# A change to a kernel

A Trainium2 kernel in raw Bass. Each change is traced through the code before it is run; then its result is given, and at the end why.

## The inputs

From the reference program:

~~~python
D_MODEL = 1024
BATCH = 1
SEQ = 256
DEPTH = 2
HEAD_DIM = 64
BLOCK = 128
LRU_WIDTH = D_MODEL // 2
LRU_BLOCKS = 8
LRU_BLOCK = LRU_WIDTH // LRU_BLOCKS
CONV_WIDTH = 4
LRU_C = 8.0
FOX_HEADS = (D_MODEL // 2) // HEAD_DIM
DIL_HEADS = (D_MODEL // 2) // HEAD_DIM
DIL_PATTERN = ((128, 1), (512, 4), (2048, 16))
SWA_Q_HEADS = (D_MODEL // 2) // HEAD_DIM
SWA_KV_HEADS = 2
SWA_WINDOW = 128
MEM_LEN = 256
XA_HEADS = 4
XA_HEAD_DIM = D_MODEL // XA_HEADS
D_FF = 4 * D_MODEL
ROPE_THETA = 10000.0
EPS = 1e-6
N_EVEN = (DEPTH + 1) // 2
N_ODD = DEPTH // 2
FOX_W = FOX_HEADS * HEAD_DIM
DIL_W = DIL_HEADS * HEAD_DIM
SWA_QW = SWA_Q_HEADS * HEAD_DIM
SWA_KW = SWA_KV_HEADS * HEAD_DIM
AB_IN = 2 * LRU_WIDTH + 3 * FOX_W + FOX_HEADS
AB_MIX = LRU_WIDTH + FOX_W
CD_IN = 3 * DIL_W + SWA_QW + 2 * SWA_KW
CD_MIX = DIL_W + SWA_QW
DEPTH_2 = 1
GRID_W = 64
N_Q_HEADS = 8
N_KV_HEADS = 2
ATTN_WIDTH = N_Q_HEADS * HEAD_DIM
KV_WIDTH = N_KV_HEADS * HEAD_DIM
Q_BLOCK = 128
DN_HEADS = 8
def setup_inputs(seed=0):
    out = dict(first_inputs(seed))
    for name, value in second_inputs(seed + 1).items():
        if name != "x":
            out[name + "_2"] = value
    return out
def setup_inputs(seed=0):
    import zlib
    import numpy as np
    out = dict(_drawn_inputs(seed))
    spreads = {}
    factors = {'lru_b_a': 8.0,
     'lru_b_i': 3.425,
     'cd_sink': 8.0,
     'xa_norm': 3.073,
     'b_ada_2': 5.005,
     'norm1_w_2': 3.358,
     'q_norm_w_2': 8.0,
     'k_norm_w_2': 8.0,
     'dn_norm_w_2': 7.719,
     'norm2_w_2': 3.332}
    for name, (base, spread) in spreads.items():
        noise = np.random.default_rng([zlib.crc32(name.encode()), seed]).standard_normal(out[name].shape)
        drawn = base * np.exp(spread * noise) if base else spread * noise
        out[name] = __import__('jax').numpy.asarray(drawn.astype(out[name].dtype))
    for name, factor in factors.items():
        out[name] = (out[name] * factor).astype(out[name].dtype)
    return out
~~~

## The kernel

This version passes the check below. Parts that the changes do not touch are left out, as marked.

~~~python
import math
from contextlib import ExitStack
import numpy as np
import concourse.bass as bass
from concourse import mybir
F32 = mybir.dt.float32
ALU = mybir.AluOpType
ACT = mybir.ActivationFunctionType
AX = mybir.AxisListType
P = 128
S = 256
D = 1024
DC = D // P
TT = S // P
# ... lines 15 to 17 left out
NE = 16
CAP = 2 * S // NE
EG = P // CAP
# ... lines 21 to 24 left out
UNIT = DC * 512
# ... lines 26 to 44 left out
def constants():
    c = np.zeros((P, NCON), np.float32)
    def put(name, a):
        at, n = CONS[name]
        a = np.asarray(a, np.float32).reshape(a.shape[0], -1)
        c[:a.shape[0], at:at + n] = a
    i = np.arange(P)
    put("ident", np.eye(P))
    put("ones", np.ones((P, P)))
    put("ehd", np.arange(16)[None, None, :] == 2 * np.arange(DC)[None, :, None] + (i // HD)[:, None, None])
    def rotation(width):
        m = np.zeros((P, P))
# ... lines 57 to 63 left out
    put("rot1", rotation(64))
    put("rot2", rotation(32))
    s, t = i[:, None], i[None, :]
    put("cum", np.stack([s <= t, s >= t], 1))
    pos = np.arange(S, dtype=np.float32)
    inv = np.float32(10000.0) ** (-np.arange(32, dtype=np.float32) / np.float32(32))
    ang = pos[None, :] * inv[i % 32][:, None]
    put("cos1", np.cos(ang))
    put("sin1", np.sin(ang))
    fr = np.float32(10000.0) ** (-(np.arange(16, dtype=np.float32) * np.float32(2.0) / np.float32(32)))
    where = np.where((i % 64 < 32)[:, None], np.floor(pos / 64)[None, :], (pos % 64)[None, :]).astype(np.float32)
    ang = where * fr[i % 16][:, None]
    put("cos2", np.cos(ang))
    put("sin2", np.sin(ang))
    q = np.arange(S)[:, None]
    k = np.arange(S)[None, :]
    d = q - k
    def blocks(m):
        return m.reshape(2, P, S).transpose(1, 0, 2)
    put("m_fox", blocks(np.where(d >= 0, 0.0, NEG)))
    times = ((d >= 0) & (d <= 128)).astype(int) + ((d >= 0) & (d % 4 == 0)) + ((d >= 0) & (d % 16 == 0))
# ... lines 85 to 91 stand in the diff
ADA_TURN = (2, 3, 4, 6, 7, 8)
ADA_DONE = (6, 8, 10, 14, 16, 16)
def dense_units(a):
    ada_units = {}
# ... lines 96 to 98 left out
    def matrix(w, n=D, c0=0):
        for c in range(c0, c0 + n, 512):
            unit(w, 0, D, c, min(512, c0 + n - c))
    matrix(a["ab_w_in"], 2560)
    matrix(a["ab_w_out"])
    for layer in range(2):
        if layer:
            matrix(a["cd_w_in"], 2048)
            unit(a["cd_w_kv"], 0, D, 0, 384)
            matrix(a["cd_w_out"])
        matrix(a["xa_w_kv"][layer], 2 * D)
        matrix(a["xa_w_q"][layer])
        matrix(a["xa_w_o"][layer])
        for i in range(8):
            unit(a["mlp_w_up"][layer], 0, D, 512 * i, 512)
            if i in ADA_AFTER:
                ada_units[len(units)] = len(ada_units)
                unit(a["w_ada_2"], 0, D, 512 * (len(ada_units) - 1), 512)
        for c in range(0, D, 512):
            for r in range(0, FF, D):
                unit(a["mlp_w_down"][layer], r, D, c, 512)
    for c0 in (1280, 768, 0):
        unit(a["w_in_2"], 0, D, c0, 512)
    unit(a["w_kv_2"], 0, D, 0, 384)
    for c0 in (1792, 2304):
        unit(a["w_in_2"], 0, D, c0, 512)
    gates_at = len(units)
    unit(a["w_in_2"], 0, D, 2848, 512)
    unit(a["w_in_2"], 0, D, 3360, 512)
    for c0 in (3872, 4384):
        unit(a["w_in_2"], 0, D, c0, 512)
    unit(a["w_attn_up_2"], 0, 512, 0, D)
    unit(a["w_dn_up_2"], 0, 512, 0, D)
    matrix(a["w_o_2"])
    return units, ada_units, gates_at
def program(nc, a, out, plan):
    ctx = ExitStack()
    with ctx:
        def sb(name, n):
            return ctx.enter_context(nc.sbuf_tensor(name, [P, n], F32))
        def sem(name):
            return ctx.enter_context(nc.semaphore(name))
        ring = sb("ring", SLOTS * UNIT)
# ... lines 142 to 148 stand in the diff
            if len(shape) == 2:
                return v.rearrange("p (a b) -> p a b", a=shape[0])
            if len(shape) == 3:
                return v.rearrange("p (a b c) -> p a b c", a=shape[0], b=shape[1])
# ... lines 153 to 156 left out
        def con(name, *shape):
            return view(cons, CONS[name][0], *(shape or (CONS[name][1],)))
        ident, ones, eps = con("ident"), con("ones"), con("eps")
        cum, neg = con("cum", 2, P), con("neg", 2, P)
        ehd = con("ehd", DC, 16)
        LATE = CONS["rot1"][0]
        w_f, w_ba, w_rt = view(small_w, 0, DC, 8), view(small_w, 64, DC, 32), view(small_w, 320, DC, NE)
        xT, hT, memT = view(xTt, 0, DC, S), view(hTt, 0, DC, S), view(side, 0, DC, S)
        qT, kT, vt, yT = (view(arena, 2048 * i, *((2, 1024) if i == 2 else (DC, S))) for i in range(4))
        pr2, pr, pT = view(arena, 8192, 4, 2, S), view(arena, 9216, 2, 2, S), view(arena, 10240, 2, 512)
        sq, epsm = view(arena, 8192, DC, S), view(more, 1152, P)
# ... lines 168 to 181 left out
        vh = [view(arena, 11264 + 512 * i, 4, P) for i in range(3)] + [view(more, 0, 4, P)]
        quarters = [more[:, S * i:S * (i + 1)] for i in range(4)]
# ... lines 184 to 186 left out
        cth, dzt = view(arena, 5120, 4, S), view(more, 0, 4, S)
# ... lines 188 to 198 left out
        d_vf, d_vs, d_v2 = view(more, 0, 2, 8, HD), view(arena, 7168, 2, 8, HD), view(arena, 8192, 2, 8, HD)
        osq = view(arena, 8192, 4, S)
        dnT = view(arena, 3072, 4, S)
        h2t, xe = (lru_w_, rtp), (view(hTt, 0, 4, 512), view(arena, 8192, 4, 512))
        rw = [more[0:NE, S * i:S * (i + 1)] for i in range(4)]
        Ph, Pq = view(arena, 10240, 2, 512), view(side, 1024, 2, 2 * P)
        tg, hg = view(side, 0, 2, S), view(side, 512, 2, S)
        hgT, yq, PGq = view(side, 1536, 2, 2, P), view(arena, 11264, 2, S), view(arena, 11776, 2, S)
        sat = [0]
        def small(*shape):
            v = view(sml, sat[0], *shape)
            sat[0] += math.prod(shape)
            return v
        hba, hbi, c4 = small(4), small(4), small(4)
        sp_t = [small(4) for _ in range(4)]
        nmx, den, es, mxr = small(2, 2), small(2, 2), small(2, 2), small(2, 2)
        csil, modc, g1s, g2s, wq8, hgt1 = small(8), small(48), small(8), small(8), small(1), small(8)
        beta, gl, gct, ekd = small(2, NE), small(2, NE), small(2, NE), small(2, NE)
        sp_a = [small(2, NE) for _ in range(4)]
        alog = small(NE)
# ... lines 219 to 224 stand in the diff
        NDENSE = len(units)
        NU = 6
        LSLOT, ASLOT, TSLOT, GSLOT, R0, R1 = ((GATES_AT - SLOTS + i) % SLOTS for i in range(SLOTS))
        slot_of = [u % SLOTS for u in range(GATES_AT)] + [R0, R1, R0, R1, R0, R1, LSLOT, R0]
        d_LT, d_AT, d_TT = (view(ring, i * UNIT, 2, 16, P) for i in (LSLOT, ASLOT, TSLOT))
        def last_in(slot, u):
            before = [v for v in range(u) if slot_of[v] == slot]
# ... lines 232 to 241 left out
        for e in range(NE):
            for j in range(NU):
                units.append((a["w_experts"][NU * e + j], D, 512))
                slot_of.append(ESLOT[(NU * e + j) % len(ESLOT)])
        nth = [slot_of[:u + 1].count(slot_of[u]) for u in range(len(units))]
        sga, sgd = view(ring, GSLOT * UNIT, DC, S), view(ring, GSLOT * UNIT + DC * S, DC, S)
        loaded = [sem(f"slot_loaded{i}") for i in range(SLOTS + 2)]
        filled = [sem(f"bank_filled{i}") for i in range(8)]
        freed = [sem(f"bank_freed{i}") for i in range(8)]
        small_w_in, filler_ready = sem("small_weights_loaded"), sem("filler_rows")
        small_in, late_in, lru_w_in = sem("small_loaded"), sem("constants_loaded"), sem("lru_w_loaded")
        x_in, mem_in, out_sent = sem("x_loaded"), sem("mem_loaded"), sem("out_sent")
        hs_ready = sem("h_scaled")
        vw_ready, vh_ready, vp_ready, v_ready = sem("value_weights_summed"), sem("memory_summed"), sem("value_copied"), sem("values")
        ws_ready, q_copied, q_ready = sem("weights_and_rows_summed"), sem("first_product_copied"), sem("quarters")
        norm_sq, h_ready = sem("norm_squares"), sem("h_ready")
        sum_ready, raw_ready = sem("squares_summed"), sem("raw_rows")
        mn_ready = sem("mem_normed")
        pads, uc_ready, gin_ready, gth_ready = sem("pads_zeroed"), sem("u_convolved"), sem("gelu_inner"), sem("gelu_tanh")
        hb_ready, ly_ready, la_ready = sem("half_biases"), sem("lru_exponent"), sem("lru_decay")
        lw_ready, lx_ready, lru_out = sem("lru_ratio"), sem("lru_root"), sem("lru_out")
        sp_abs, sp_exp, f_ready = sem("softplus_abs"), sem("softplus_exp"), sem("forget_cumulated")
        rot_ready = sem("rotated")
        mx_ready, p_ready, pn_ready, pt_ready = sem("row_max"), sem("probs_raw"), sem("probs_scaled"), sem("probs_turned")
        hid_ready = sem("mlp_squared")
        c_tanh, c_ready, ada_ready = sem("c_tanh"), sem("c_silu"), sem("modulation_rows_summed")
        cin_ready, cv_ready, cvt_ready, cvs_ready = sem("conv_in"), sem("convolved"), sem("conv_tanh"), sem("conv_silu")
        l2_sq, l2_ready = sem("head_squares"), sem("head_normed")
        ba_th, g_ready, gc_ready, gx_ready = sem("beta_tanh"), sem("log_decay"), sem("cumulated"), sem("decay_rate")
        dd_ready, dec_ready, er_ready = sem("decay_diff"), sem("decay_exp"), sem("decay_row_exp")
        kg_ready, kd_ready, ekd_ready, ekx_ready = sem("decayed_kq"), sem("decayed_k_rows"), sem("tile_decay"), sem("tile_exp")
# ... lines 273 to 278 stand in the diff
        dve_step, act_step = sem("dve_step"), sem("act_step")
        blocks_out, blocks_in, inv_out = sem("blocks_stored"), sem("blocks_loaded"), sem("inverses_stored")
        tc_in, tt_in, t64_in = sem("small_inverses_loaded"), sem("diagonals_loaded"), sem("wide_inverses_loaded")
        one_ready, tt_zero, t64_zero, solved = sem("identity"), sem("diagonals_zeroed"), sem("wide_zeroed"), sem("solved")
        inv_ready, s_zero = sem("head_roots_inverted"), sem("states_zeroed")
# ... lines 284 to 292 left out
        for _s, _h in STAGES:
            FIRST_HEAD[_s] = sum(HEADS[s] for s in FIRST_HEAD)
# ... lines 295 to 300 left out
        TOK = (slice(0, P), slice(P, S))
        FEAT = (slice(0, S), slice(S, 2 * S))
        product_done, down_unit, value_unit = {}, {}, {}
        def wide_sum(k):
            return wsum[2][:, k, :] if k < 3 else rs[:, :]
        NORMS = ("ab", "mem", "xa0", "mlp0", "cd", "xa1", "mlp1", "final", "n1", "n2")
        SUMMED = ("mem", "xa0", "mlp0", "cd", "xa1", "mlp1", "final")
        FOLDED = ("mlp0", "cd", "mlp1")
        def raw(k):
# ... lines 310 to 316 left out
        def copied(eng, *names):
            for name in names:
                b, _, use = fillings[name]
                eng.wait_ge(freed[b], use)
# ... lines 321 to 330 left out
        def _(pe):
            at, bank, hs = [0], [0], [0]
            def fill(name, b=None):
                if b is None:
                    b = bank[0]
                    bank[0] = (b + 1) % 4
                if taken[b]:
                    pe.wait_ge(freed[b], taken[b])
                taken[b] += 1
                fillings[name] = (b, None, taken[b])
                return pb[:, b, :]
            def mark(ins, name, complete=True, u=None):
                b, _, use = fillings[name]
                marks[b] += 1
                ins.then_inc(filled[b], 1)
                if complete:
                    fillings[name] = (b, marks[b], use)
                if u is not None:
                    unit_read[u] = (b, marks[b])
# ... lines 350 to 356 left out
            def mm(o, l, r, st, sp):
                return nc.tensor.matmul(o, l, r, start=st, stop=sp)
            def chunk_wait(signal):
                base = hs[0]
                hs[0] += 8
                return lambda k: pe.wait_ge(signal, base + k + 1)
            def columns(tag, rhs, kc=DC, ready=None, middle=None, banks=(None, None), order=None):
                w, u = take()
                nt = w.shape[2] // P
                for b in range(0, nt, 2):
                    ps = fill(f"{tag}{b // 2}", banks[b // 2])
                    for j in range(2):
                        for i, k in enumerate(order or range(kc)):
                            if ready is not None and b == 0 and j == 0:
                                ready(i)
                            last = mm(ps[:, j * S:(j + 1) * S], w[:, k, (b + j) * P:(b + j + 1) * P],
# ... lines 373 to 382 stand in the diff
                pe.wait_ge(sum_ready, SUMMED.index(tag) + 1)
                mark(mm(ps[:, 0:S], ones, squares_[:, 0, :], True, True), f"norm_{tag}")
            def rows(tag, lhs, w, u, c0, n):
                for t in range(TT):
# ... lines 387 to 390 left out
                    mark(last, f"{tag}{t}", u=u if t == TT - 1 else None)
            def twice(tag, w):
                for g in range(2):
                    ps = fill(f"{tag}{g}")
                    for k in range(DC):
                        last = mm(ps[:, 0:S], w[:, k, g * P:(g + 1) * P], hT[:, k, :], k == 0, k == DC - 1)
                    mark(last, f"{tag}{g}")
            def norm(tag, sq=sq):
                ps = fill(f"norm_{tag}")
                for c in range(DC):
                    pe.wait_ge(norm_sq, 8 * NORMS.index(tag) + c + 1)
                    last = mm(ps[:, 0:S], ones, sq[:, c, :], c == 0, c == DC - 1)
                mark(last, f"norm_{tag}")
            gate_unit = [None, None]
            def gates(n, part, parts, b=None):
# ... lines 406 to 410 left out
                for m in range(2 * DC * part // parts, 2 * DC * (part + 1) // parts):
                    j, k = divmod(m, DC)
                    c = 2 * (n % 2) + j
                    last = mm(ps[:, j * S:(j + 1) * S], w[:, k, c * P:(c + 1) * P], hT[:, k, :], k == 0, k == DC - 1)
# ... lines 415 to 573 left out
            def turn_gates(e):
                pe.wait_ge(PG_ready, e + 1)
                ps = fill(f"pg{e}", 2)
                for t in range(TT):
                    last = nc.tensor.transpose(ps[:, t * P:(t + 1) * P], Pq[:, e % 2, t * P:(t + 1) * P], ident)
                mark(last, f"pg{e}")
# ... lines 580 to 597 left out
            def combine(e):
                copied(pe, f"dn{e}", f"pg{e}")
                for c in range(2):
                    for q in range(4):
                        last = nc.tensor.matmul(pb[:, 4 + q, c * S:(c + 1) * S], yq[quad(q), e % 2, c * P:(c + 1) * P],
                                                PGq[quad(q), e % 2, :], start=e == 0 and c == 0, stop=e == NE - 1,
                                                skip_group_check=True)
# ... lines 605 to 611 left out
            ready = chunk_wait(h_ready)
# ... lines 613 to 640 left out
            def cross(layer):
                columns(f"xk{layer}_0_", raw, ready=lambda k: pe.wait_ge(mn_ready, 9 * layer + k + 1), banks=(5, 6))
# ... lines 643 to 670 left out
                ready = chunk_wait(h_ready)
# ... lines 672 to 689 left out
            def mlp(layer):
                raw_columns(f"up{layer}_0_", f"mlp{layer}")
                ready = chunk_wait(h_ready)
# ... lines 693 to 697 left out
                for i in range(8):
# ... lines 699 to 713 left out
                    for n in order:
# ... lines 715 to 717 left out
                        for k in range(4):
                            if side_ == 0 and n < 2 and k % 2 == 0:
                                pe.wait_ge(hid_ready, 16 * layer + 4 * g + 2 * n + k // 2 + 1)
                            last = nc.tensor.matmul(pq[j[0]][:, FEAT[j[1]]], rows_[l](k), cols_[r](k),
                                                    start=g == 0 and k == 0 and n < 4, stop=g == 3 and k == 3,
                                                    skip_group_check=True)
# ... lines 724 to 737 left out
            ready = chunk_wait(h_ready)
# ... lines 739 to 769 left out
            pe.wait_ge(sum_ready, SUMMED.index("final") + 1)
# ... lines 771 to 773 left out
            pe.wait_ge(norm_sq, 8 * NORMS.index("final") + 16)
# ... lines 775 to 777 left out
            ready = chunk_wait(h_ready)
# ... lines 779 to 951 left out
            for b in range(2):
                ps = [fill(f"do{e}{b}", (0, 6)[e] + b) for e in range(2)]
                for c in (2 * b, 2 * b + 1):
                    for t in range(TT):
# ... lines 956 to 958 left out
                            mm(o[e], (d_vf if t == 0 else d_vs)[:, e, 2 * c, :], d_AT[:, 0, 8 * e + 2 * c + t, :], True, False)
                        for e in range(2):
                            mm(o[e], (d_vf if t == 1 else d_vs)[:, e, 2 * c + 1, :], d_AT[:, 1, 8 * e + 2 * c + t, :], False, False)
                        for e in range(2):
# ... lines 963 to 968 stand in the diff
                ps = fill(f"au{b}")
                for j in range(2):
                    for k in range(4):
                        last = mm(ps[:, j * S:(j + 1) * S], w[:, k, (2 * b + j) * P:(2 * b + j + 1) * P], gaT[:, k, :], k == 0, k == 3)
# ... lines 973 to 975 left out
                if b == 1:
                    head_spread("on", range(2), rs[0:16, :], 3, 5)
            pe.wait_ge(dn_ready, 2)
            w, u = take()
            for b in range(4):
                ps = fill(f"du{b}")
                for j in range(2):
                    for k in range(4):
# ... lines 984 to 999 stand in the diff
                    for c in range(4):
                        last = nc.tensor.transpose(ps[:, c * P:(c + 1) * P], hT[:, 4 * i + c, t * P:(t + 1) * P], ident)
                    mark(last, f"h2_{t}{i}")
            pe.wait_ge(aff_ready, 1)
            ps = fill("affT")
# ... lines 1005 to 1019 stand in the diff
                                  Ph[:, t, g * P:(g + 1) * P], t == 0, t == 1)
# ... lines 1021 to 1035 stand in the diff
        def full(eng, name):
            b, m, _ = fillings[name]
            eng.wait_ge(filled[b], m)
            return pb[:, b, :], freed[b]
        def pairs(ps):
            return ps.rearrange("p (a b) -> p a b", a=2)
        def fours(ps):
            return ps.rearrange("p (a b) -> p a b", a=4)
        @block.sync
        def _(sp):
# ... lines 1046 to 1069 left out
            sp.dma_start(xT, a["xT"].rearrange("(c p) t -> p c t", p=P)).then_inc(x_in, 16)
# ... lines 1071 to 1097 left out
            for c in range(4):
                sp.wait_ge(fin_out, c + 1)
                sp.dma_start(out.rearrange("(c p) t -> p c t", p=P)[:, 2 * c:2 * c + 2, :],
                             xT[:, 2 * c:2 * c + 2, :]).then_inc(out_sent, 16)
            sp.wait_ge(out_sent, 64)
        @block.gpsimd
        def _(pool):
# ... lines 1105 to 1108 left out
            for c in range(DC):
                nc.gpsimd.tensor_scalar(raw(c), memT[:, c, :], col("mem_norm1", c), None, ALU.mult).then_inc(mn_ready, 1)
# ... lines 1111 to 1144 left out
        def _(act):
            def fn(o, i, f, **kw):
                return nc.scalar.activation(o, i, f, **kw)
            steps = [0]
            def link(ins):
                steps[0] += 1
                ins.then_inc(act_step, 1)
                act.wait_ge(act_step, steps[0])
            def copy(name, dst, src=lambda ps: ps, scale=1.0):
                ps, free = full(act, name)
                fn(dst, src(ps), ACT.Copy, scale=scale).then_inc(free, 1)
            def squares(src, names=None, signal=None, base=0, dst=sq):
                for c in range(DC):
                    if names is not None:
                        copied(act, names[c])
                    if signal is not None:
                        act.wait_ge(signal, base + c + 1)
                    fn(dst[:, c, :], src[:, c, :], ACT.Square).then_inc(norm_sq, 1)
            def pair_squares(tag):
                for i in range(4):
                    copied(act, f"{tag}{i // 2}_{i % 2}")
                    fn(sq[:, 2 * i:2 * i + 2, :], xT[:, 2 * i:2 * i + 2, :], ACT.Square).then_inc(norm_sq, 2)
            def root(tag):
                ps, free = full(act, f"norm_{tag}")
                fn(rt[:, :], ps[:, 0:S], ACT.Sqrt, scale=1.0 / D, bias=eps).then_inc(free, 1)
                if tag in ("xa0", "cd", "xa1"):
                    fn(warm, eps, ACT.Exp)
            shifted = [0]
            def shift(at):
                for c in range(DC):
                    shifted[0] += 1
                    act.wait_ge(hs_ready, shifted[0])
                    fn(hT[:, c, :], hT[:, c, :], ACT.Identity, bias=modc[:, at + c:at + c + 1]).then_inc(h_ready, 1)
# ... lines 1178 to 1180 left out
            def gates(n):
                ps, free = full(act, f"sg{n // 2}_{n % 2}")
                dst = (sga, sgd)[n // 4]
                fn(dst[:, 2 * (n % 4):2 * (n % 4) + 2, :], pairs(ps), ACT.Tanh, scale=0.5).then_inc(free, 1)
# ... lines 1185 to 1240 left out
            fn(sp_t[1], sp_t[0], ACT.Exp, scale=-1.0).then_inc(sp_exp, 1)
            fn(csil, col("c", 0, 8), ACT.Tanh, scale=0.5).then_inc(c_tanh, 1)
# ... lines 1243 to 1246 left out
            fn(fz[1], fz[0], ACT.Exp, scale=-1.0).then_inc(sp_exp, 1)
# ... lines 1248 to 1250 left out
            for c in range(4):
                ps, free = full(act, f"lr{c}")
                fn(l_r[:, c, :], ps[:, 0:S], ACT.Tanh, scale=0.5, bias=hba[:, c:c + 1])
                fn(l_i[:, c, :], ps[:, S:2 * S], ACT.Tanh, scale=0.5, bias=hbi[:, c:c + 1]).then_inc(free, 1)
            copy("ab_q0", qT[:, 0:2, :], pairs, 0.125)
            act.wait_ge(gin_ready, 1)
            fn(l_g, l_g, ACT.Tanh, scale=math.sqrt(2.0 / math.pi)).then_inc(gth_ready, 1)
# ... lines 1258 to 1262 left out
            fn(l_r, l_r, ACT.Sqrt, scale=0.5).then_inc(lx_ready, 1)
# ... lines 1264 to 1268 left out
            def mem_squares(i):
                if i in (1, 2):
                    act.wait_ge(mem_in, 16)
                    c = 4 * i - 4
                    fn(hT[:, c:c + 4, :], memT[:, c:c + 4, :], ACT.Square).then_inc(norm_sq, 4)
            paired(FOX, lambda c: yT[:, 4 + c, :], mem_squares)
            def cross(layer, added):
# ... lines 1276 to 1283 left out
                for i in range(2):
                    b, m = product_done["value", layer, i, 0]
                    act.wait_ge(filled[b], m)
                    fn(vt[:, 0, 512 * i:512 * i + S], pb[:, b, 0:S], ACT.Copy).then_inc(vp_ready, 1)
# ... lines 1288 to 1290 left out
            def mlp(layer):
# ... lines 1292 to 1296 left out
                for i in range(2):
# ... lines 1298 to 1303 left out
                    for c in FINISHED[4 * i:4 * i + 4]:
                        copied(act, f"dn{layer}_{c // 4}_{c % 4}")
                        if layer == 0:
                            fn(sq[:, c, :], xT[:, c, :], ACT.Square).then_inc(norm_sq, 1)
                        else:
                            fn(sq[:, c, :], xT[:, c, :], ACT.Square)
                            fn(raw(c), xT[:, c, :], ACT.Square, scale=col("final_norm", c)).then_inc(norm_sq, 2)
# ... lines 1311 to 1327 left out
            fn(rt[:, :], ps[:, 0:S], ACT.Sqrt, scale=1.0 / D, bias=eps2).then_inc(free, 1)
            ps, free = full(act, "norm_final")
            fn(raw(1), ps[:, 0:S], ACT.Sqrt, scale=1.0 / D, bias=eps).then_inc(free, 1)
# ... lines 1331 to 1333 left out
            def head_root(tag, dst, scale):
                ps, free = full(act, f"{tag}_sum")
                fn(dst, ps[0:16, 0:S], ACT.Sqrt, scale=scale, bias=eps[0:16, :]).then_inc(free, 1)
            def silu_tanh(g):
                act.wait_ge(cv_ready, 4 * (g + 1))
                fn(cth, cv[:, (4, 0, 8)[g]:(4, 0, 8)[g] + 4, :], ACT.Tanh, scale=0.5).then_inc(cvt_ready, 1)
            ps, _ = full(act, "ba")
            fn(beta, ps[:, 0:64].rearrange("p (t n) -> p t n", t=2)[:, :, 0:NE], ACT.Tanh, scale=0.5).then_inc(ba_th, 1)
# ... lines 1342 to 1345 left out
            fn(sp_a[1], sp_a[0], ACT.Exp, scale=-1.0).then_inc(sp_exp, 1)
            fn(alog, col("a_log", 0, NE), ACT.Exp).then_inc(sp_exp, 1)
# ... lines 1348 to 1368 left out
            fn(ekd, ekd, ACT.Exp).then_inc(ekx_ready, 1)
            for t in range(TT):
                copy(f"av{t}", gv[:, t, :], lambda ps: ps[:, 0:P])
            for h in range(8):
# ... lines 1373 to 1376 left out
                fn(two, two, ACT.Exp).then_inc(dec_ready, 1)
# ... lines 1378 to 1382 left out
                if h in (5, 7):
                    i = h // 2 - 2
                    ps, _ = full(act, f"dz{i}")
                    fn(dzt[:, 2 * i:2 * i + 2, :], pairs(ps), ACT.Tanh, scale=0.5).then_inc(dzt_ready, 1)
# ... lines 1387 to 1392 left out
            for t in range(TT):
                copy(f"tok0{t}", ktok[:, t, :])
            for t in range(TT):
                copy(f"tok1{t}", vtok[:, t, :], scale=0.5)
# ... lines 1397 to 1415 left out
                for e in range(2):
                    copy(f"do{e}{b}", d_o[half(e), 2 * b:2 * b + 2, :], lambda ps: pairs(ps[half(e), :]))
            for r in range(2):
                copied(act, f"do0{r}", f"do1{r}")
# ... lines 1420 to 1445 stand in the diff
        def _(dve):
            V = nc.vector
            steps = [0]
            def link(ins):
                steps[0] += 1
                ins.then_inc(dve_step, 1)
                dve.wait_ge(dve_step, steps[0])
            def invert(tag):
                copied(dve, f"norm_{tag}")
                link(V.reciprocal(rs[:, :], rt[:, :]))
            def by_rstd(n):
                return rs[:, :].unsqueeze(1).broadcast_to([P, n, S])
            def norm(tag, gain, dst=None, signal=None):
                invert(tag)
                for c in range(DC):
                    V.scalar_tensor_tensor((hT if dst is None else dst)[:, c, :], xT[:, c, :], gain(c), rs[:, :],
                                           ALU.mult, ALU.mult).then_inc(h_ready if signal is None else signal, 1)
            def shifted_norm(tag, gain):
                invert(tag)
                for c in range(DC):
                    V.scalar_tensor_tensor(hT[:, c, :], xT[:, c, :], gain[:, c:c + 1], rs[:, :], ALU.mult, ALU.mult
                                           ).then_inc(hs_ready, 1)
            def add(tag, gain=None):
                for i in range(4):
                    name = f"{tag}{i // 2}_{i % 2}"
                    ps, free = full(dve, name)
                    V.tensor_tensor(xT[:, 2 * i:2 * i + 2, :], xT[:, 2 * i:2 * i + 2, :], pairs(ps), ALU.add).then_inc(free, 1)
                    if gain is not None:
                        copied(dve, name)
                        for c in (2 * i, 2 * i + 1):
                            V.tensor_scalar(raw(c), xT[:, c, :], gain(c), None, ALU.mult).then_inc(raw_ready, 1)
            def sum_pairs(tag):
                base = 8 * NORMS.index(tag)
                for i in range(1, 4):
                    dve.wait_ge(norm_sq, base + 2 * i + 2)
                    link(V.tensor_tensor(sq[:, 0:2, :], sq[:, 0:2, :], sq[:, 2 * i:2 * i + 2, :], ALU.add))
                V.tensor_tensor(sq[:, 0, :], sq[:, 0, :], sq[:, 1, :], ALU.add).then_inc(sum_ready, 1)
# ... lines 1483 to 1494 left out
            def paired(items, more_=None):
                for item in items:
                    stage, p = item
                    for e in range(2):
                        n = first(item) + e
                        ps, free = full(dve, f"s{n}")
                        for qb in range(2):
                            nk = P if qb == 0 else S
                            start = col("sink", 2 * p + e) if stage == "swa" else NEG
                            ins = V.tensor_tensor_reduce(
                                out=pr2[:, n % 4, qb, 0:nk], in0=ps[:, qb * S:qb * S + nk],
                                in1=con(CAUSAL[stage], 2, S)[:, qb, 0:nk],
                                scale=1.0, scalar=start, op0=ALU.add, op1=ALU.max, accum_out=mxr[:, e, qb:qb + 1])
                        ins.then_inc(free, 1)
                        copied(dve, f"s{n}")
                        V.tensor_scalar(nmx[:, e, :], mxr[:, e, :], -1.0, None, ALU.mult).then_inc(mx_ready, 1)
# ... lines 1511 to 1523 left out
            def attention(stage, between=None):
                h0, heads = FIRST_HEAD[stage], HEADS[stage]
                def row_max(h):
                    n = h0 + h
                    ps, free = full(dve, f"s{n}")
                    V.tensor_reduce(nmx[:, n % 2, :], pairs(ps), AX.X, ALU.max, negate=True).then_inc(mx_ready, 1)
                def scale(h):
# ... lines 1531 to 1600 left out
            def sum_memory():
                dve.wait_ge(norm_sq, 8 * NORMS.index("mem") + 8)
                link(V.tensor_tensor(hT[:, 0:4, :], hT[:, 0:4, :], hT[:, 4:8, :], ALU.add))
                link(V.tensor_tensor(hT[:, 0:2, :], hT[:, 0:2, :], hT[:, 2:4, :], ALU.add))
                V.tensor_tensor(hT[:, 0, :], hT[:, 0, :], hT[:, 1, :], ALU.add).then_inc(sum_ready, 1)
            paired(FOX, sum_memory)
            invert("mem")
            for c in range(DC):
                V.scalar_tensor_tensor(raw(c), memT[:, c, :], col("mem_norm0", c), rs[:, :], ALU.mult, ALU.mult).then_inc(mn_ready, 1)
# ... lines 1610 to 1621 left out
            def prepare_values(layer, i):
                u, base = value_unit[layer, i], 4 * (2 * layer + i)
# ... lines 1624 to 1631 left out
                def summed(j):
                    dve.wait_ge(vw_ready, base + j)
# ... lines 1634 to 1687 left out
            def modulated(i):
                ps, free = full(dve, f"ada{i}")
                V.tensor_tensor(modc[:, 4 * i:4 * i + 4], ps[:, 0:4], col("b_ada", 4 * i, 4), ALU.add).then_inc(free, 1)
            def mlp(layer, gain=None):
# ... lines 1692 to 1721 left out
                for at, c in enumerate(FINISHED):
# ... lines 1723 to 1727 left out
                    V.tensor_tensor(xT[:, c, :], xT[:, c, :], ps[:, 0:S], ALU.add).then_inc(free, 1)
                    if gain is not None:
                        copied(dve, name)
                        V.tensor_scalar(raw(c), xT[:, c, :], gain(c), None, ALU.mult).then_inc(raw_ready, 1)
# ... lines 1732 to 1787 left out
            def add_both(at):
                c = FINISHED[at]
                dve.wait_ge(norm_sq, 8 * NORMS.index("final") + 2 * at + 2)
# ... lines 1791 to 1796 left out
            def add_square(at):
                c = FINISHED[at]
                dve.wait_ge(norm_sq, 8 * NORMS.index("cd") + at + 1)
# ... lines 1800 to 1830 left out
            for c in range(DC):
                V.scalar_tensor_tensor(hT[:, c, :], xT[:, c, :], gg[:, c:c + 1], rs[:, :], ALU.mult, ALU.mult).then_inc(hs_ready, 1)
# ... lines 1833 to 1835 left out
            dve.wait_ge(hs_ready, 8)
# ... lines 1837 to 1852 left out
            def head_inverse(tag, dst, src_):
                copied(dve, f"{tag}_sum")
                V.reciprocal(dst, src_).then_inc(inv_ready, 1)
# ... lines 1856 to 1968 left out
            def by_beta(v, e):
                return v[:, e, :, :].rearrange("p c d -> p (c d)").unsqueeze(2).broadcast_to([P, 8, HD])
# ... lines 1971 to 1978 left out
                                          ps.rearrange("p (c d x) -> p c d x", d=2, x=HD)[:, :, d, :], ALU.subtract)
                ins.then_inc(free, 1)
            for e in range(2):
                ps, free = full(dve, f"vm{e}")
# ... lines 1983 to 1988 stand in the diff
                o = d_o[:, 2 * r:2 * r + 2, :]
                V.scalar_tensor_tensor(o, o, col("dn_norm"), pairs(ps), ALU.mult, ALU.mult).then_inc(free, 1)
                copied(dve, f"on{r}")
                V.scalar_tensor_tensor(dnT[:, 2 * r:2 * r + 2, :], o, 0.5, dz[:, 2 * r:2 * r + 2, :],
                                       ALU.mult, ALU.mult).then_inc(dn_ready, 1)
            for tag, dst in (("au", sga), ("du", sgd)):
                for b in range(4):
# ... lines 1996 to 2000 left out
                    if tag == "du":
                        copied(dve, f"du{b}", f"au{b}")
                        V.tensor_tensor(sga[:, 2 * b:2 * b + 2, :], sga[:, 2 * b:2 * b + 2, :], z, ALU.add).then_inc(mg_ready, 1)
            for i in range(4):
                ps, free = full(dve, f"wo{i // 2}_{i % 2}")
                for j in range(2):
                    c = 2 * i + j
# ... lines 2008 to 2018 stand in the diff
            ins.then_inc(aff_ready, 1)
            ps, free = full(dve, "affT")
            V.tensor_copy(rw[0], ps[0:NE, 0:S]).then_inc(free, 1)
            copied(dve, "affT")
            for r in range(CAP // 8):
                now = rw[0] if r == 0 else rw[1]
                link(V.max(top8[0:NE, :], now))
# ... lines 2026 to 2043 stand in the diff
                                aff[:, :, e:e + 1].unsqueeze(3).broadcast_to([P, TT, 4, CAP]), ALU.mult).then_inc(PG_ready, 1)
# ... lines 2045 to 2051 stand in the diff
                V.scalar_tensor_tensor(tg[:, e % 2, :], tg[:, e % 2, :], 1.0, ps[:, 0:S], ALU.add, ALU.mult).then_inc(eg_ready, 1)
                dve.wait_ge(eg_ready, e + 1)
                V.scalar_tensor_tensor(hg[:, e % 2, :], tg[:, e % 2, :], 0.5, ps[:, S:2 * S],
                                       ALU.mult, ALU.mult).then_inc(hg_ready, 1)
# ... lines 2056 to 2061 stand in the diff
                for j in range(2):
                    c = 2 * i + j
                    ins = V.scalar_tensor_tensor(xT[:, c, :], ps[:, j * S:(j + 1) * S], modc[:, 40 + c:41 + c], xT[:, c, :],
                                                 ALU.mult, ALU.add)
                ins.then_inc(fin_out, 1)
def kernel(**inputs):
    import concourse.bacc as bacc
    from concourse.bass_utils import run_bass_kernel_spmd
    a = {k: np.asarray(v) for k, v in inputs.items()}
    def as_cols(v):
        return v.reshape(-1, P).T
    def spread(v):
        return np.broadcast_to(v.reshape(1, -1), (P, v.size))
    packed = {
# ... lines 2076 to 2083 left out
        "q_norm": as_cols(np.tile(a["q_norm_w_2"].ravel(), 2)), "k_norm": as_cols(np.tile(a["k_norm_w_2"].ravel(), 2)),
        "dn_norm": as_cols(np.tile(a["dn_norm_w_2"].ravel(), 2)),
        "fox_b": as_cols(np.concatenate([a["fox_b_f"].ravel(), np.zeros(P - 8, np.float32)])),
        "sink": spread(a["cd_sink"]), "a_log": spread(a["a_log_2"]), "dt_bias": spread(a["dt_bias_2"]),
    }
    lru_w = np.zeros((P, 8, P), np.float32)
# ... lines 2090 to 2095 left out
    def grouped(w):
        return np.concatenate([w[:, 0:64], w[:, 0:64], w[:, 64:128], w[:, 64:128], w[:, 128:256]], axis=1)
    arrays = {
        "xT": np.ascontiguousarray(a["x"][0].T), "memT": np.ascontiguousarray(a["mem"][0].T),
        "cols": np.ascontiguousarray(np.concatenate([packed[n] for n in COLS], axis=1)),
# ... lines 2101 to 2129 left out
~~~

## The check

Each version is built for the chip and then run in the instruction-level simulator with its race detector on. The run must end, and the outputs must be finite and agree with the reference within bounds. A version can fail by a data race, a semaphore race, a deadlock, NaN or inf, wrong values, a read of memory that it has not written, or a refusal by the build. The simulator fills memory that was never written with NaN and refuses most reads of bytes that still belong to an earlier tile.

## Change 1, to the kernel above

~~~diff
--- before.py
+++ after.py
@@ -85,7 +85,7 @@
     put("m_dil", blocks(np.where(times > 0, np.log(np.maximum(times, 1)), NEG)))
     put("m_swa", blocks(np.where((d >= 0) & (d <= 127), 0.0, NEG)))
     put("neg", np.stack([np.where(s <= t, 0.0, NEG), np.where(s >= t, 0.0, NEG)], 1))
-    put("slot", np.broadcast_to(np.arange(CAP), (P, CAP)))
+    put("slot", np.broadcast_to(np.arange(1, CAP + 1), (P, CAP)))
     put("eps", np.full((P, 1), EPS))
     return c
 ADA_AFTER = (0, 1, 2, 4, 5, 6)
@@ -142,7 +142,7 @@
         xTt, hTt, side = sb("xT", DC * S), sb("hT", DC * S), sb("side", 2080)
         cols, cons, small_w = sb("cols", NCOL), sb("cons", NCON), sb("small_w", 64 + 256 + 128)
         arena, lru_w_, rtp = sb("arena", 13104), sb("lru_w", 1024), sb("root_pairs", 1024)
-        more, rt, rs, sml = sb("more", 1280), sb("root", S), sb("rstd", S), sb("sml", 760)
+        more, rt, rs, sml = sb("more", 1280), sb("root", S), sb("rstd", S), sb("sml", 820)
         pb = ctx.enter_context(nc.psum_tensor("pb", [P, 8, 512], F32))
         def view(t, at, *shape):
             v = t[:, at:at + math.prod(shape)]
@@ -219,6 +219,7 @@
         betaF, betaS = small(2, 4, 2), small(2, 4, 2)
         aff, selc, raff = small(2, NE), small(2, NE), small(2)
         top8, warm, eps2, gg, spare = small(8), small(1), small(1), small(8), small(4)
+        shifts_rt, logits, root_tok, rstd_tok = small(NE), small(2, NE), small(2), small(2)
         units = [(a["w_dense"][u], *size) for u, size in enumerate(plan[0])]
         ada_units = plan[1]
         GATES_AT = plan[2]
@@ -273,6 +274,7 @@
         dn_ready, dzt_ready = sem("delta_gated"), sem("dz_tanh")
         mg_ready = sem("merged")
         rt_mx, rt_e, aff_ready = sem("router_max"), sem("router_exp"), sem("affinity")
+        rt_root = sem("token_root")
         sel_ready, P_ready, PG_ready = sem("selection"), sem("one_hot"), sem("one_hot_gated")
         eth_ready, eg_ready, hg_ready = sem("expert_tanh"), sem("expert_gate"), sem("expert_hidden")
         fin_out = sem("result_chunks")
@@ -373,10 +375,10 @@
                                       rhs(k) if callable(rhs) else rhs[:, k, :], i == 0, i == kc - 1)
                     mark(last, f"{tag}{b // 2}", u=u if b + 2 >= nt else None)
                     if b == 0 and middle is not None:
-                        norm_of_sum(middle)
+                        middle()
             def raw_columns(tag, norm_tag):
                 base = 8 * FOLDED.index(norm_tag)
-                columns(tag, raw, ready=lambda i: pe.wait_ge(raw_ready, base + i + 1), middle=norm_tag,
+                columns(tag, raw, ready=lambda i: pe.wait_ge(raw_ready, base + i + 1), middle=lambda: norm_of_sum(norm_tag),
                         order=FINISHED if norm_tag == "cd" else None)
             def norm_of_sum(tag, squares_=sq, b=None):
                 ps = fill(f"norm_{tag}", b)
@@ -963,6 +965,11 @@
                             end[e] = mm(o[e], d_S[:, e, 2 * c + d2, :], d_qg[:, 2 * c + d2, :], False, True)
                 for e in range(2):
                     mark(end[e], f"do{e}{b}")
+            pe.wait_ge(hs_ready, 1)
+            ps = fill("shifts_rt", 4)
+            for k in range(DC):
+                last = mm(ps[:, 0:NE], modc[:, 24 + k:25 + k].broadcast_to([P, P]), w_rt[:, k, :], k == 0, k == DC - 1)
+            mark(last, "shifts_rt")
             copied(pe, *outs("gqa"))
             w, u = take()
             for b in range(4):
@@ -984,16 +991,23 @@
                         last = mm(ps[:, j * S:(j + 1) * S], w[:, k, (2 * b + j) * P:(2 * b + j + 1) * P], dnT[:, k, :], k == 0, k == 3)
                 mark(last, f"du{b}", u=u if b == 3 else None)
             columns("wo0_", sga, ready=lambda k: pe.wait_ge(mg_ready, k // 2 + 1))
-            columns("wo1_", sga)
-            norm("n2")
             ready = chunk_wait(h_ready)
-            ps = fill("router")
-            for k in range(DC):
-                ready(k)
-                for t in range(TT):
-                    last = nc.tensor.matmul(ps[:, 16 * t:16 * t + 16], hT[:, k, t * P:(t + 1) * P], w_rt[:, k, :],
-                                            start=k == 0 and t == 0, stop=k == DC - 1, skip_group_check=True)
-            mark(last, "router")
+            def route(chunks):
+                if chunks[0] == 0:
+                    fill("router", 4)
+                for k in chunks:
+                    ready(k)
+                    for t in range(TT):
+                        nc.tensor.matmul(pb[:, 4, 16 * t:16 * t + 16], hT[:, k, TOK[t]], w_rt[:, k, :],
+                                         start=k == 0 and t == 0, stop=k == DC - 1, skip_group_check=True)
+                    pe.wait_ge(norm_sq, 8 * NORMS.index("n2") + k + 1)
+                    for t in range(TT):
+                        last = nc.tensor.matmul(pb[:, 4, 32 + t:33 + t], sq[:, k, TOK[t]], ones[:, 0:1],
+                                                start=False, stop=k == DC - 1, skip_group_check=True)
+                if chunks[-1] == DC - 1:
+                    mark(last, "router")
+            columns("wo1_", sga, middle=lambda: route(range(0, 4)))
+            route(range(4, 8))
             for t in range(TT):
                 for i in range(2):
                     ps = fill(f"h2_{t}{i}")
@@ -1005,15 +1019,19 @@
             for t in range(TT):
                 last = nc.tensor.transpose(ps[0:NE, t * P:(t + 1) * P], aff[:, t, :], ident)
             mark(last, "affT")
+            for q in range(4):
+                fill(f"sum{q}", 4 + q)
+            for i in range(20):
+                nc.tensor.matmul(pb[:, 7, 0:P], ident, ident, start=True, stop=True)
             pe.wait_ge(sel_ready, 1)
             ps = fill("selT")
             for t in range(TT):
                 last = nc.tensor.transpose(ps[:, 16 * t:16 * t + 16], rw[2][:, t * P:(t + 1) * P], ident[0:NE, 0:NE])
             mark(last, "selT")
-            pe.wait_ge(P_ready, 1)
             copied(pe, "h2_00", "h2_01", "h2_10", "h2_11")
             def gather(g, i, b=None):
                 ps = fill(f"xe{g}{i}", b)
+                pe.wait_ge(P_ready, 1 if g == 0 else 2)
                 for c in range(4):
                     for t in range(TT):
                         last = mm(ps[:, c * P:(c + 1) * P], h2t[t][:, (4 * i + c) * P:(4 * i + c + 1) * P],
@@ -1021,15 +1039,13 @@
                 mark(last, f"xe{g}{i}")
             gather(0, 0)
             gather(0, 1)
-            for q in range(4):
-                fill(f"sum{q}", 4 + q)
             for e in range(NE):
-                turn_gates(e)
                 if e % EG == 0:
                     copied(pe, f"xe{e // EG}0", f"xe{e // EG}1")
                 gate_up(e)
                 if e < 6:
                     gather(1 + e // 2, e % 2, 2)
+                turn_gates(e)
                 turn_hidden(e)
                 down(e)
                 combine(e)
@@ -1420,26 +1436,30 @@
                 head_squares(osq[:, 2 * r:2 * r + 2, :], d_o[:, 2 * r:2 * r + 2, :])
             head_root("on", rt[0:16, :], 1.0 / HD)
             squares(xT, residual("wo"))
-            root("n2")
-            shift(24)
+            ps, _ = full(act, "router")
+            fn(root_tok, ps[:, 32:34], ACT.Sqrt, scale=1.0 / D, bias=eps).then_inc(rt_root, 1)
             fn(warm, eps, ACT.Exp)
             act.wait_ge(rt_mx, 1)
-            ps, free = full(act, "router")
             for t in range(TT):
-                ins = fn(aff[:, t, :], ps[:, NE * t:NE * t + NE], ACT.Exp, bias=nmx[:, 0, t:t + 1],
+                ins = fn(aff[:, t, :], logits[:, t, :], ACT.Exp, bias=nmx[:, 0, t:t + 1],
                          accum_out=raff[:, t:t + 1])
-            ins.then_inc(free, 1)
+            ins.then_inc(rt_e, 1)
             for t in range(TT):
                 for i in range(2):
-                    copy(f"h2_{t}{i}", h2t[t][:, 512 * i:512 * (i + 1)])
-            copy("xe00", xe[0][:, :, 0:P], fours)
+                    copy(f"h2_{t}{i}", h2t[t][:, 512 * i:512 * (i + 1)], scale=rstd_tok[:, t:t + 1])
+            def gathered(g, i):
+                ps, free = full(act, f"xe{g}{i}")
+                for c in range(4):
+                    k = 4 * i + c
+                    ins = fn(xe[i][:, c, g * P:(g + 1) * P], ps[:, c * P:(c + 1) * P], ACT.Identity, bias=modc[:, 24 + k:25 + k])
+                ins.then_inc(free, 1)
+            gathered(0, 0)
             for e in range(NE):
-                copy(f"pg{e}", PGq[:, e % 2, :], lambda ps: ps[:, 0:S])
                 ps, _ = full(act, f"gu{e}")
                 fn(tg[:, e % 2, :], ps[:, 0:S], ACT.Tanh, scale=0.5).then_inc(eth_ready, 1)
                 if e < 6:
-                    g, i = 1 + e // 2, e % 2
-                    copy(f"xe{g}{i}", xe[i][:, :, g * P:(g + 1) * P], fours)
+                    gathered(1 + e // 2, e % 2)
+                copy(f"pg{e}", PGq[:, e % 2, :], lambda ps: ps[:, 0:S])
                 copy(f"ht{e}", hgT[:, e % 2, :, :], lambda ps: ps[:, 0:S].rearrange("p (c n) -> p c n", c=2))
                 copy(f"dn{e}", yq[:, e % 2, :], lambda ps: ps[:, 0:S])
         @block.vector
@@ -1983,6 +2003,9 @@
                 V.tensor_tensor(d_vs[:, e, :, :], eights(ps), by_beta(betaS, e), ALU.mult).then_inc(free, 1)
             V.scalar_tensor_tensor(g2s, modc[:, 32:40], 1.0, col("norm2", 0, 8), ALU.add, ALU.mult)
             link(V.tensor_scalar(hgt1, modc[:, 16:24], 0.5, None, ALU.mult))
+            ps, free = full(dve, "shifts_rt")
+            V.tensor_copy(shifts_rt, ps[:, 0:NE]).then_inc(free, 1)
+            copied(dve, "shifts_rt")
             head_inverse("on", rs[0:16, :], rt[0:16, :])
             for r in range(2):
                 ps, free = full(dve, f"on{r}")
@@ -2008,11 +2031,19 @@
                     ins = V.scalar_tensor_tensor(xT[:, c, :], ps[:, j * S:(j + 1) * S], hgt1[:, c:c + 1], xT[:, c, :],
                                                  ALU.mult, ALU.add)
                 ins.then_inc(free, 1)
-            shifted_norm("n2", g2s)
-            ps, _ = full(dve, "router")
-            V.tensor_reduce(nmx[:, 0, :], ps[:, 0:32].rearrange("p (t n) -> p t n", t=2), AX.X, ALU.max,
-                            negate=True).then_inc(rt_mx, 1)
+                copied(dve, f"wo{i // 2}_{i % 2}")
+                for c in (2 * i, 2 * i + 1):
+                    V.tensor_scalar(hT[:, c, :], xT[:, c, :], g2s[:, c:c + 1], None, ALU.mult).then_inc(h_ready, 1)
+            dve.wait_ge(rt_root, 1)
+            link(V.reciprocal(rstd_tok, root_tok))
+            ps, free = full(dve, "router")
+            for t in range(TT):
+                ins = V.scalar_tensor_tensor(logits[:, t, :], ps[:, NE * t:NE * t + NE], rstd_tok[:, t:t + 1], shifts_rt,
+                                             ALU.mult, ALU.add)
+            ins.then_inc(free, 1)
             copied(dve, "router")
+            V.tensor_reduce(nmx[:, 0, :], logits, AX.X, ALU.max, negate=True).then_inc(rt_mx, 1)
+            dve.wait_ge(rt_e, 1)
             link(V.reciprocal(raff, raff))
             for t in range(TT):
                 ins = V.tensor_scalar(aff[:, t, :], aff[:, t, :], raff[:, t:t + 1], None, ALU.mult)
@@ -2026,18 +2057,15 @@
                 link(V.match_replace(rw[1], top8[0:NE, :], now, -1.0))
             link(V.tensor_tensor(rw[3], rw[1], rw[0], ALU.not_equal))
             link(V.tensor_tensor_scan(rw[2], rw[3], rw[3], 0.0, ALU.add, ALU.max))
-            link(V.tensor_tensor(rw[2], rw[2], rw[3], ALU.mult))
-            V.tensor_scalar(rw[2], rw[2], -1.0, None, ALU.add).then_inc(sel_ready, 1)
+            V.tensor_tensor(rw[2], rw[2], rw[3], ALU.mult).then_inc(sel_ready, 1)
             ps, free = full(dve, "selT")
             V.tensor_copy(selc, ps[:, 0:32].rearrange("p (t n) -> p t n", t=2)).then_inc(free, 1)
             copied(dve, "selT")
-            def by_slot(v):
-                return v.unsqueeze(2).broadcast_to([P, NE, CAP])
-            for t in range(TT):
-                ins = V.tensor_tensor(Ph[:, t, :].rearrange("p (e r) -> p e r", e=NE),
-                                      con("slot").unsqueeze(1).broadcast_to([P, NE, CAP]), by_slot(selc[:, t, :]), ALU.is_equal)
-            ins.then_inc(P_ready, 1)
-            dve.wait_ge(P_ready, 1)
+            for e0, n in ((0, EG), (EG, NE - EG)):
+                V.tensor_tensor(Ph[:, :, e0 * CAP:(e0 + n) * CAP].rearrange("p t (e r) -> p t e r", e=n),
+                                con("slot").unsqueeze(1).unsqueeze(1).broadcast_to([P, TT, n, CAP]),
+                                selc[:, :, e0:e0 + n].unsqueeze(3).broadcast_to([P, TT, n, CAP]), ALU.is_equal).then_inc(P_ready, 1)
+            dve.wait_ge(P_ready, 2)
             def gated(e):
                 V.tensor_tensor(Pq[:, e % 2, :].rearrange("p (t q r) -> p t q r", t=TT, q=4),
                                 Ph[:, :, e * CAP:(e + 1) * CAP].unsqueeze(2).broadcast_to([P, TT, 4, CAP]),
@@ -2045,7 +2073,9 @@
             gated(0)
             gated(1)
             ps, free = full(dve, "xe01")
-            V.tensor_copy(xe[1][:, :, 0:P], fours(ps)).then_inc(free, 1)
+            for c in range(4):
+                ins = V.tensor_scalar(xe[1][:, c, 0:P], ps[:, c * P:(c + 1) * P], modc[:, 28 + c:29 + c], None, ALU.add)
+            ins.then_inc(free, 1)
             for e in range(NE):
                 dve.wait_ge(eth_ready, e + 1)
                 ps, free = full(dve, f"gu{e}")
@@ -2056,6 +2086,7 @@
                 dve.wait_ge(hg_ready, e + 1)
                 V.nop().then_inc(free, 1)
                 if e + 2 < NE:
+                    full(dve, f"pg{e}")
                     gated(e + 2)
             for i in range(4):
                 ps, _ = full(dve, f"sum{i}")
~~~

### Trace

1. Hunks in order.
 - `slot` becomes 1..32. `sml` goes 760→820.
 - New smalls: `shifts_rt` 16, `logits` 2x16, `root_tok` 2, `rstd_tok` 2. New semaphore `rt_root`.
 - `columns` now calls `middle()`, and `raw_columns` passes a lambda.
 - PE: `shifts_rt` in bank 4; `norm("n2")` removed; `route` accumulates logits and sums of squares in bank 4, half of it inside `wo1_`.
 - PE: sum fills move up, with 20 matmuls into bank 7; `gather` waits on `P_ready` 1 or 2; `turn_gates` moves after `gather`.
 - ACT: `root_tok`, exp from `logits`, scaled h2 copies, `gathered` adds the shift, `pg` copied later.
 - DVE: shift copy, hT = xT*g2s per chunk, `rstd_tok`, `logits`, the `sel` rank without -1, one-hot in two parts, `xe01` with shift, `full(dve, pg)` before `gated(e+2)`.

2. Space. The new smalls total 16+32+2+2 = 52 floats and `sml` gains 60, so the tile holds them. The SBUF growth is 240 bytes per partition; NCOL and NCON are left out, so the total cannot be formed.

3. Algebra. The old h was x·g2·rstd + shift. Logits are now rstd·((x·g2)W) + shift·W. `shifts_rt` has stationary `modc[:, 24 + k:25 + k].broadcast_to([P, P])`, giving every output row sum_p modc[p]·w[p,n]; eight chunks complete it. Column step 0 lies within the step range the Trainium skill's TensorE page gives for fast weight load. Each slot selects one token, so adding the shift after the gather equals gathering the shifted row. For k = 4i+c the ACT bias is column 24+k, and for i=1 DVE uses 28+c. They agree.

4. Is modc written before the PE reads it? `pe.wait_ge(hs_ready, 1)` is met by the n1 scaling on DVE, whose gain comes from modc and which follows the layer 1 MLP. The twelve `modulated` calls belong to the MLP phases; their exact lines are left out. `w_rt` had no wait of its own in the removed router block.

5. Bank 4, `shifts_rt`. `fill("shifts_rt", 4)` waits for the last `freed[4]`. The DVE reads it right after `hgt1`, before `head_inverse`. Can this close a cycle? PE issues it after the `do` products and before `au`; nothing there needs `head_inverse`, which serves `on`, issued later. The copy frees the bank, and `copied(dve, "shifts_rt")` covers the later read.

6. Bank 4, router. At k=0, t=0 `start` is true with 128 output partitions: the PSUM page says bits of the whole bank in all four quadrants clear. Columns 16..31 and 32, 33 then find clear bits and overwrite; k=1..7 accumulate. No other start goes to bank 4 while this is open: `wo1_` uses the rotation 0..3. Contents: 32 logits plus two sums, [P,1] each, from `sq[:, k, TOK[t]]` against `ones[:, 0:1]`.

7. Waits in `route`. First call: k=0..3 need h_ready base+1..4, made by DVE after `wo0_0` and `wo0_1`, both marked before `wo1_`. The squares of those chunks wait for the same frees. Base of n2 is 8·9 = 72; final ends at 56+16 = 72, so k=0 waits 73 and k=7 waits 80. Second call: chunks 4..7 follow `wo1_0` and `wo1_1`, both already issued. `last` is assigned in the call that marks. No deadlock. h_ready gains eight from DVE in place of ACT's eight, so the base holds.

8. Early hT write. DVE now writes hT chunk 0 after `wo0_0`, earlier than before. PE readers of hT, the gate products, were issued earlier, and matmuls complete in program order. ACT's n1 shift on hT was consumed by those PE products. xT is read after `copied(dve, ...)`, g2s after the link behind it.

9. Router chain. ACT reads columns 32:34, then `rt_root`. DVE waits for it, links the reciprocal, then reads the bank, so the two engines do not share bank 4 at once. `scalar_tensor_tensor` has one PSUM input, with scalar and second input in SBUF. `copied(dve, "router")` precedes the max; `rt_mx` precedes ACT's exp; `rt_e` replaces the removed ACT free as the guard for `raff` and `aff`. ACT reads `rstd_tok` in the h2 copies after `rt_mx`, later than its write. Per-partition scale is an ACTIVATE operand by the ScalarE page; tokens are on partitions there, so the index t fits.

10. Rotation. Removing `norm_n2` and the rotated router shifts h2, affT, selT and xe by two banks. `fill` waits on each bank's own count. With h2 in four banks, affT waits for the first ACT copy, which comes after `rt_mx` and needs nothing from affT.

11. Warm matmuls. Sum fills wait on freed[4..7]; freed[4] came from DVE before `aff_ready`. Twenty writes go to bank 7 columns 0:128, nobody reads them, and `combine(0)` with c=0 starts again there: bits clear, data overwritten; c=1 overwrites columns 256..511.

12. Selection. Scan·mask gives 1..32 for chosen tokens and 0 otherwise; `slot` 1..32 matches and 0 matches none. Part one covers experts 0..3 (Ph columns 0..127), part two covers 4..15 (128..511). `gather(0,*)` reads g=0 only, after count 1; g=1..3 wait for 2. Operands have three free dims, as `gated` has. `dve.wait_ge(P_ready, 2)` covers `gated`.

13. Expert loop. e=0: gate_up, gather(1,0) in bank 2, pg0 in bank 2; ACT frees gu-side, xe10, pg0 in that order. e=4 needs xe10 and xe11, gathered at e=0 and 1. e=6 and later has no gather. May `gated(e+2)` overwrite Pq while pg{e} is being turned? gu{e} no longer implies pg{e}, but `full(dve, f"pg{e}")` waits for the transposes. For e=15 nothing is written. PGq at e is written after ACT waited dn{e-1}, which follows combine(e-2) on the PE. Banks of gu, ht and dn are in omitted lines.

14. xe[1] overlays sq. Its write follows `xe01` being filled, later on the PE than the last read of sq in `route`. xe[0] overlays hT, and its write follows the h2 transposes likewise.

15. Forecast. No fault was found. The riskiest new access is Pq's rewrite against the delayed turn, closed by `full(dve, f"pg{e}")`; next is the shared bank 4 read, closed by `dve.wait_ge(rt_root, 1)`. Residual doubt lies in the broadcast stationary operand and in omitted lines. A pass is expected.

Verdict before the run: it passes the check (chance of passing: 82 in 100).

### Result

The version passed the check. It also gave the right result on a Trainium2 chip.

## Why change 1 passed

A near version failed with a data race:

~~~text
RaceCondition: Single-core race (core 0)
READ(side) without proper synchronization with prior op WRITE(side) which is DVE instruction #1277, but this READ is only synchronized with DVE instructions through #1274.
Prior Instruction I-9805 : DVE TensorTensor out=[dt.float32@side_set+1024:[[2080, 128], [1, 256]]] in=[dt.float32@arena_set+10304:[[13104, 128], [512, 2], [0, 4], [1, 32]], dt.float32@sml_set+431:[[820, 128], [16, 2], [0, 4], [0, 32]]] op=AluOpType.mult  update:S[one_hot_gated]++1
[cut]
~~~

From that version to this one:

~~~diff
--- before.py
+++ after.py
@@ -2087,4 +2087,5 @@
                 V.nop().then_inc(free, 1)
                 if e + 2 < NE:
+                    full(dve, f"pg{e}")
                     gated(e + 2)
             for i in range(4):
~~~

The easiest place to break is the two-deep buffer `Pq[:, e % 2, ...]`. Before the change, `turn_gates(e)` stood ahead of `gate_up(e)` on the PE. DVE's `full(dve, f"gu{e}")` therefore also covered the transposes that read `Pq`, since the Trainium skill's TensorE page says MATMULs complete in program order. The change puts `turn_gates(e)` after `gate_up(e)` and the gather, so `gu{e}` proves nothing about `pg{e}`. `pe.wait_ge(PG_ready, e + 1)` is only a lower bound: it does not hold back `gated(e + 2)`, which rewrites the same half.

`full(dve, f"pg{e}")` waits for the mark on the last transpose of `pg{e}` before that rewrite. It closes no cycle: those transposes need from this chain only `gated(e)`, already issued, and a bank 2 freed by ACT.

The near version lacks only this line. Its message names DVE writing `side_set+1024`, which is `Pq` half 0, from `arena_set+10304`. `Ph` starts at 10240 and 64 = 2·32, so this is `gated(2)`. The reader is not named; likely it is a transpose of `pg0`, ordered only through DVE #1274 while the write is #1277. The rule comes from the code and the message: a buffer's rewrite by one engine must wait for its last reader on another engine.

The trace in hindsight. The forecast was right. Step 13 decided it: it asked whether `gated(e+2)` may overwrite `Pq` while `pg{e}` is being turned, noted that "gu{e} no longer implies pg{e}", and closed it with `full(dve, f"pg{e}")`. The near version's race confirms that this line is needed. No step that the forecast rests on is false, but step 13's "ACT frees gu-side" is loose: ACT only signals `eth_ready` for `gu0`, and DVE's `V.nop().then_inc(free, 1)` frees its bank.

The pass settles for this build the residual doubt about the broadcast stationary operand, and the chip's right result supports it there too. Steps 4 and 13 leaned on left-out lines for the `modulated` calls and for the banks of `gu`, `ht` and `dn`; step 2 could form no total. The build and run leave no failure there.

To carry over. When a consumer of a double-buffered tile is moved later on its engine, check which wait told the writer that the old half was read; a wait on a product issued before the moved reader no longer covers it.
